# A change to a kernel

A Trainium2 kernel in Tile. Each change is traced through the code before it is run; then its result is given, and at the end why.

## The inputs

From the reference program:

~~~python
D_MODEL = 1024
BATCH = 1
SEQ = 256
DEPTH = 4
N_MIXERS = 3
EPS = 1e-6
N_GLA = (DEPTH + 2) // 3
N_SGU = (DEPTH + 1) // 3
N_FOX = DEPTH // 3
GLA_HEADS = 4
GLA_DK = D_MODEL // (2 * GLA_HEADS)
GLA_DV = D_MODEL // GLA_HEADS
GLA_KD = GLA_HEADS * GLA_DK
GLA_VD = GLA_HEADS * GLA_DV
GLA_RANK = 16
GLA_NORMALIZER = 16.0
GLA_CHUNK = 64
GLA_IN = 2 * GLA_KD + 2 * GLA_VD + GLA_RANK
SGU_WIDTH = D_MODEL
SGU_GROUPS = 4
SGU_GDIM = SGU_WIDTH // SGU_GROUPS
SGU_CHUNK = 128
SGU_IN = 3 * SGU_WIDTH
FOX_HEADS = 16
FOX_DH = 64
FOX_AD = FOX_HEADS * FOX_DH
FOX_BLOCK = 128
FOX_IN = 4 * FOX_AD + FOX_HEADS
FORGET_BIAS_INIT = 2.0
DEPTH_2 = 1
D_CONV = D_MODEL
CONV_WIDTH = 3
HEAD_DIM = 64
HEADS_PER_GROUP = 8
DILATED_GROUPS = ((128, 1), (512, 4), (2048, 16))
N_ATTN_HEADS = HEADS_PER_GROUP * len(DILATED_GROUPS)
D_ATTN = N_ATTN_HEADS * HEAD_DIM
D_ATTN_OUT = HEADS_PER_GROUP * HEAD_DIM
BLOCK = 128
ROT_DIM = HEAD_DIM // 4
ROPE_THETA = 500000.0
PEER_HEADS = 8
def setup_inputs(seed=0):
    out = dict(first_inputs(seed))
    for name, value in second_inputs(seed + 1).items():
        if name != "x":
            out[name + "_2"] = value
    return out
def setup_inputs(seed=0):
    import zlib
    import numpy as np
    out = dict(_drawn_inputs(seed))
    spreads = {}
    factors = {'fox_b_f': 2.865,
     'norm_mix_2': 15.166,
     'gate_bias_2': 33.517,
     'norm_ffn_2': 112.72,
     'final_norm_2': 185.467,
     'peer_w_query_2': 2.916,
     'peer_sub_keys_2': 2.883,
     'peer_down_2': 3.521,
     'peer_up_2': 2.864,
     'w_attn_out_2': 4.625}
    for name, (base, spread) in spreads.items():
        noise = np.random.default_rng([zlib.crc32(name.encode()), seed]).standard_normal(out[name].shape)
        drawn = base * np.exp(spread * noise) if base else spread * noise
        out[name] = __import__('jax').numpy.asarray(drawn.astype(out[name].dtype))
    for name, factor in factors.items():
        out[name] = (out[name] * factor).astype(out[name].dtype)
    return out
~~~

## The kernel

This version passes the check below. Parts that the changes do not touch are left out, as marked.

~~~python
import math
from contextlib import ExitStack
import numpy as np
import concourse.bass as bass
from concourse import mybir
F32 = mybir.dt.float32
F32R = mybir.dt.float32r
I32 = mybir.dt.int32
U32 = mybir.dt.uint32
AF = mybir.ActivationFunctionType
ALU = mybir.AluOpType
AX = mybir.AxisListType
P = 128
S = 256
D = 1024
KT = D // P
NTB = S // P
EPS = 1e-6
NEG = -1.0e30
CH = 1024
RAW = 4
HIGH = 6
LEAD = 5
# ... lines 24 to 29 stand in the diff
COLS = {}
def _layout():
    o = 0
    for name, n in [("g_pre", 32), ("g_post", 32), ("b_mod", 96), ("c", 8), ("b_a", 8),
                    ("g_head", 16), ("gate_bias", 16), ("conv_w", 24), ("norm_mix", 8),
                    ("norm_ffn", 8), ("g_q", 1), ("g_k", 1), ("b_f", 1)]:
        COLS[name] = o
        o += n
    return o
NCOLS = _layout()
def build(nc, tc, I, out, dbg=None):
    with ExitStack() as ctx:
        ctx.enter_context(tc.manual_schedule())
# ... lines 43 to 54 stand in the diff
    tt = nc.vector.tensor_tensor
    ts = nc.vector.tensor_scalar
    stt = nc.vector.scalar_tensor_tensor
    mm = nc.tensor.matmul
    def pj():
        return ps_j.tile([P, 512], F32, tag="pj", name="pj")
    def pm():
        return ps_m.tile([P, 512], F32, tag="pm", name="pm")
    def flat(ap):
        return ap.rearrange("p a b -> p (a b)")
    tasks, later = [], []
    def add(gen, to=tasks):
        to.append(gen)
    def tick():
        for g in list(tasks):
            try:
                next(g)
            except StopIteration:
                tasks.remove(g)
        tick_later()
    def drain():
        while tasks:
            tick()
    def tick_later():
        for g in list(later):
            try:
                next(g)
            except StopIteration:
                later.remove(g)
        return bool(later)
# ... lines 85 to 96 stand in the diff
        nc.gpsimd.memset(r, 0.0)
    rows_i = [0]
    def col(name, i=0, n=1):
        o = COLS[name] + i
        return cols[:, o:o + n]
    sc = const.tile([P, KT], F32, name="sc")
    act(sc, col("c", 0, 8), AF.Silu)
    LN_EXP, EXP_TANH, SILU_SIN = "natural_log_exp_and_others", "exp_and_others", "silu_and_others"
    warm = nc.scalar.preload_act_table_set
    warm(LN_EXP)
    plan = []
    def plan_fm(t, n, nk=KT):
        plan.extend((t[c], nk) for c in range(n))
    def plan_tm(t, n):
        plan.extend((t[g, c], 2) for g in range(n) for c in range(4))
    for l in range(4):
        if l in (0, 3):
            j = l // 3
            plan_tm(I["gla_v"][j], 2)
            plan_fm(I["gla_qk"][j], 8)
            plan_fm(I["gla_z"][j], 8)
            plan_fm(I["gla_out"][j], 8)
        elif l == 1:
            plan_tm(I["sgu_v"], 2)
            plan_fm(I["sgu_uz"], 16)
            plan_fm(I["sgu_out"], 8)
        else:
            plan_tm(I["fox_qkv"], 6)
            plan_fm(I["fox_z"], 8)
            plan_fm(I["fox_out"], 8)
    plan_tm(I["hyb_qkv"], 9)
    plan_fm(I["hyb_fm"], 40)
    plan_fm(I["hyb_conv"], 8)
    plan_fm(I["hyb_attn"], 4, 4)
    plan_fm(I["hyb_out"], 8)
    first_query = len(plan)
    plan_fm(I["w_query"], 16)
    raw, parts = {}, {}
    nxt_w = [0]
    def w_load(i):
        if i < len(plan):
            raw[i] = wpool.tile([P, CH], F32, tag="wr", name="wr")
            nc.sync.dma_start(raw[i], plan[i][0])
    def w_split(i):
        if i >= len(plan):
            return
        w = raw.pop(i)
        wh = spool.tile([P, CH], F32R, tag="wh", name="wh")
        wl = spool.tile([P, CH], F32R, tag="wl", name="wl")
        act(wh, w, AF.Copy)
        c = POOL_COLS if i < first_query else 0
        if c:
            nc.gpsimd.tensor_tensor(wl[:, 0:c], w[:, 0:c], wh[:, 0:c].bitcast(F32), op=ALU.subtract)
        tt(wl[:, c:], w[:, c:], wh[:, c:].bitcast(F32), op=ALU.subtract)
        a = plan[i][1]
        parts[i] = (wh.rearrange("p (a b) -> p a b", a=a), wl.rearrange("p (a b) -> p a b", a=a))
        w_load(i + RAW)
    held = []
    def w_next(hold=False):
        i = nxt_w[0]
        nxt_w[0] += 1
        if hold:
            held.append(i + LEAD)
        else:
            w_split(i + LEAD)
        return parts.pop(i)
    def w_late():
        while held:
            w_split(held.pop(0))
    mods = {}
    mctx = ExitStack()
    mpool = mctx.enter_context(tc.tile_pool(name="mpool", bufs=3))
# ... lines 169 to 175 left out
    def m_load(i):
        if i < len(mchunks):
            l, part, kt = mchunks[i]
            if i < MFIRST and i % 2:
                mraw[i] = wpool.tile([P, D], F32, tag="wr", name="wm")
            else:
                mraw[i] = mpool.tile([P, D], F32, tag="wmod", name="wmod")
            nc.sync.dma_start(mraw[i], I["w_mod"][l, part, kt])
    def m_step():
# ... lines 185 to 189 left out
        w = mraw.pop(i)
        if kt == 0:
            mods[l, part, "acc"] = mpool.tile([P, D], F32, tag="macc", name="macc", bufs=2)
        acc = mods[l, part, "acc"]
        if i >= MFIRST:
            m_load(i + 2)
        if kt == 0:
            ts(acc, w, sc[:, 0:1], None, op0=ALU.mult)
        else:
            stt(acc, w, sc[:, kt:kt + 1], acc, op0=ALU.mult, op1=ALU.add)
        if kt == KT - 1:
            add(m_cols(l, part), later)
    def m_cols(l, part):
        acc = mods.pop((l, part, "acc"))
        mc = tiny.tile([P, 8], F32, tag=f"modc{part}", name="modc", bufs=2)
        mods[l, part] = mc
        for _ in range(0 if part == SHIFT else 3):
            yield
        p = pm()
        for g in range(2):
            mm(p[32 * g:32 * g + 32, :], ones[:, 0:32], acc[:, g * 512:(g + 1) * 512], start=True, stop=True)
        yield
        R = next_rows()
        act(R[0:64], p[0:64], AF.Copy)
        yield
        pc = pm()
        pcv = pc.rearrange("p (t g) -> p t g", g=P)
        for t in range(4):
            nc.tensor.transpose(pcv[:, t, 0:64], R[0:64, t * P:(t + 1) * P], ident[0:64, 0:64])
        tt(mc.rearrange("p (g t) -> p t g", t=4), pc.rearrange("p (t g r) -> p t g r", g=4, r=32)[:, :, 0:2, 0],
           col("b_mod", l * 24 + part * 8, 8).rearrange("p (g t) -> p t g", t=4), op=ALU.add)
        if part == SCALE:
            stt(mc, mc, 1.0, col("g_pre", l * 8, 8), op0=ALU.add, op1=ALU.mult)
        elif part == GATE:
            tt(mc, mc, col("g_post", l * 8, 8), op=ALU.mult)
    def mod_steps(per_tick):
        for n in per_tick:
            for _ in range(n):
# ... lines 228 to 232 left out
    def rsqrt(ss, n, scale, tag):
        v = tiny.tile([P, n], F32, tag=f"rv{tag}", name="rv")
        ts(v, ss, scale, EPS, op0=ALU.mult, op1=ALU.add)
        return power(v, n, tag)
    def power(v, n, tag):
        r = tiny.tile([P, n], F32, tag=f"rr{tag}", name="rr")
        nc.gpsimd.tensor_tensor(r, v, mhalf[:, 0:n], op=ALU.pow)
        return r
    def rowsum(p, g, sq, first, last):
        mm(p[32 * g:32 * g + 32, 0:S], ones[:, 0:32], sq, start=first, stop=last)
    def rows_to_cols(p, n):
        h = 32 * n
        R = next_rows()
        act(R[0:h, 0:S], p[0:h, 0:S], AF.Copy)
        pc = pm()
        pcv = pc[:, 0:2 * P].rearrange("p (t g) -> p t g", g=P)
        for tb in range(NTB):
            nc.tensor.transpose(pcv[:, tb, 0:h], R[0:h, tb * P:(tb + 1) * P], ident[0:h, 0:h])
        return pcv
    def bcast_rows(p, o, c0, c1):
        for tb, c in ((0, c0), (1, c1)):
            nc.tensor.transpose(p[:, o + tb * P:o + (tb + 1) * P], c.to_broadcast([P, P]), ident)
    def split(src, H, L):
        act(H, src, AF.Copy)
        tt(L, src, H.bitcast(F32), op=ALU.subtract)
    def new_h(full):
        h = npool.tile([P, KT, S], F32, tag="h", name="h") if full else None
        return h, npool.tile([P, KT, S], F32R, tag="hH", name="hH"), npool.tile([P, KT, S], F32R, tag="hL", name="hL")
    def make_h(rb, A, B, hs, before=None):
        h, hH, hL = hs
# ... lines 263 to 293 left out
    def proj_fm(n, H, L, consume, nk=KT, per_block=False, hold=False):
        nb = KT // nk
        for b in range(n * nb):
            if b % nb == 0:
                wh, wl = w_next(hold=hold and b == n * nb - 1)
# ... lines 299 to 312 left out
    def proj_tm(n, H, L, consume):
        for gi in range(n):
            ps = [pj() for _ in range(NTB)]
            for c in range(4):
                wh, wl = w_next()
# ... lines 318 to 355 left out
        tt(a, a, r1, op=ALU.mult)
        ms = tiny.tile([P, 2], F32, tag="s0", name="s0")
        tt(ms, a, s0[0], op=ALU.add)
# ... lines 359 to 375 left out
    def log_sigmoid(dst, raw_, bias, lp, shape, np_=P):
# ... lines 377 to 379 left out
        act(t1, t1, AF.Exp, scale=-1.0)
# ... lines 381 to 383 left out
        act(t1, t1, AF.Ln, bias=one_c[:np_])
        yield
        tt(dst, dst, t1, op=ALU.subtract)
    def gated(o, oH, oL, hH, hL, zt, ready, tanh=False):
        zs = {}
        def gate():
            last = None
            for b in range(KT):
# ... lines 392 to 397 left out
                last = b
# ... lines 399 to 410 left out
        proj_fm(8, hH, hL, c_z, per_block=True)
    def gla(l, hs, lp, nA, nB, nF):
        j = l // 3
        h, hH, hL = hs
# ... lines 415 to 433 left out
        def decay():
# ... lines 435 to 443 left out
            raws = []
            for hp in range(2):
                pl = pm()
                for m in range(2):
                    hd = hp * 2 + m
# ... lines 449 to 477 left out
        def c_q(c, p):
            stt(flat(q[:, 2 * c:2 * c + 2]), p, float(P) ** -0.5, flat(eq[0][:, 2 * c:2 * c + 2]),
                op0=ALU.mult, op1=ALU.mult)
# ... lines 481 to 503 left out
        def outs(hd):
# ... lines 505 to 507 left out
            for d in range(2):
                f0 = hd * 256 + d * P
                po = p[:, d * S:(d + 1) * S]
# ... lines 511 to 518 left out
        def mix():
# ... lines 520 to 538 left out
            for hp in range(2):
                rb = pm()
                for m in range(2):
                    hd = 2 * hp + m
# ... lines 543 to 552 left out
        gated(o, oH, oL, hH, hL, lp.tile([P, KT, S], F32, name="zt"), ready)
        drain()
        return out_proj(oH, oL, lp.tile([P, KT, S], F32, tag="v", name="pr"), l, nA, nB, nF)
    def sgu(l, hs, lp, nA, nB, nF):
        h, hH, hL = hs
# ... lines 558 to 574 left out
        def ln():
# ... lines 576 to 579 left out
            for tb in range(NTB):
                ts(v[:, tb], v[:, tb], nm[:, tb:tb + 1], None, op0=ALU.add)
                jk = lp.tile([P, D], F32, tag="jk", name="jk")
# ... lines 583 to 611 left out
        gated(u, oH, oL, hH, hL, lp.tile([P, KT, S], F32, name="zt"), ready)
        drain()
        return out_proj(oH, oL, lp.tile([P, KT, S], F32, tag="v", name="pr"), l, nA, nB, nF)
    def transpose_blocks(src, dst, nblk, scale, done=None):
# ... lines 616 to 631 left out
    def fox(l, hs, lp, nA, nB, nF):
        h, hH, hL = hs
# ... lines 634 to 682 left out
        def pair(blk):
            ps = [pm(), pm()]
# ... lines 685 to 692 left out
            for e in range(2):
# ... lines 694 to 700 left out
                for i, (_, o0, n) in enumerate(SP):
                    act(pr[:, o0:o0 + n], pr[:, o0:o0 + n], AF.Exp, scale=0.125, bias=st[:, 2 + i:3 + i],
                        accum_out=st[:, 4 + i:5 + i])
# ... lines 704 to 723 left out
            po = pm()
            for kb, o0, n in ((0, 0, S), (1, P, P)):
                for e in range(2):
                    hd = 2 * blk + e
# ... lines 728 to 741 left out
        gated(o, oH, oL, hH, hL, npool.tile([P, KT, S], F32, tag="h", name="zt"), ready, tanh=True)
        drain()
        return out_proj(oH, oL, lp.tile([P, KT, S], F32, tag="qkT", name="pr"), l, nA, nB, nF)
    def hybrid(hs):
        h, hH, hL = hs
        with tc.tile_pool(name="hyb", bufs=1) as lp:
# ... lines 748 to 775 left out
            def rotary(half):
                for tb in range(NTB):
# ... lines 778 to 782 left out
                    tt(w1[:, 0], t1, cs, op=ALU.mult)
                    tt(w1[:, 1], t2, sn, op=ALU.mult)
                    tt(w1[:, 2], t2, cs, op=ALU.mult)
                    tt(w1[:, 3], t1, sn, op=ALU.mult)
                    tt(t1, w1[:, 0], w1[:, 1], op=ALU.subtract)
                    tt(t2, w1[:, 2], w1[:, 3], op=ALU.add)
                    yield
                yield from transpose_blocks(qk[:, :, half * 1536:(half + 1) * 1536],
                                            qkT[:, 12 * half:12 * half + 12], 12, None)
            def mask():
                for _ in range(8):
                    yield
                nc.scalar.dma_start(msk, I["hyb_mask"])
            add(mask())
            add(angles())
            proj_tm(3, hH, hL, c_qk)
            add(rotary(0))
            proj_tm(3, hH, hL, lambda g, tb, p: c_qk(g + 3, tb, p))
# ... lines 801 to 803 left out
            proj_tm(3, hH, hL, c_v)
            aHL = npool.tile([P, 2, 4, S], F32R, tag="h", name="aHL")
            aH, aL = aHL[:, 0], aHL[:, 1]
            QB = ((0, 384), (384, 768))
            def pair(blk):
                prt = lp.tile([P, 2, 1152], F32, tag="prh", name="prh", bufs=2)
                prs = [prt[:, 0], prt[:, 1]]
                st = tiny.tile([P, 2, 2, 4], F32, tag="sth", name="sth")
                for g in range(3):
                    b = g * 4 + blk
                    ps = [pm(), pm()]
                    for o0, q0, n in ((0, 0, P), (P, P, S)):
                        for e in range(2):
                            rs = slice(e * 64, e * 64 + 64)
                            mm(ps[e][:, o0:o0 + n], qkT[rs, b, q0:q0 + P], qkT[rs, 12 + b, 0:n], start=True, stop=True)
                    for e in range(2):
                        for i, (o0, n, d0) in enumerate(((0, P, g * P), (P, S, 384 + g * S))):
                            nc.vector.tensor_tensor_reduce(out=prs[e][:, d0:d0 + n], in0=ps[e][:, o0:o0 + n],
                                                           in1=msk[:, d0:d0 + n], scale=1.0, scalar=-3.0e38,
                                                           op0=ALU.add, op1=ALU.max, accum_out=st[:, e, i, g:g + 1])
                    yield
                mx = tiny.tile([P, 2, 2], F32, tag="mxh", name="mxh")
                ls = tiny.tile([P, 2, 2], F32, tag="lsh", name="lsh")
                nc.vector.tensor_reduce(mx, st[:, :, :, 0:3], axis=AX.X, op=ALU.max)
                ts(mx, mx, -0.125, None, op0=ALU.mult)
                for e in range(2):
                    for i, (o0, n) in enumerate(QB):
                        act(prs[e][:, o0:o0 + n], prs[e][:, o0:o0 + n], AF.Exp, scale=0.125, bias=mx[:, e, i:i + 1],
                            accum_out=ls[:, e, i:i + 1])
                yield
                nc.vector.reciprocal(ls, ls)
                for e in range(2):
                    for i, (o0, n) in enumerate(QB):
                        ts(prs[e][:, o0:o0 + n], prs[e][:, o0:o0 + n], ls[:, e, i:i + 1], None, op0=ALU.mult)
                yield
                po = pm()
                def pv(g, pT):
                    for kb, o0, n in ((0, 0, S), (1, P, P)):
                        for e in range(2):
                            hd = g * 8 + 2 * blk + e
                            mm(po[e * 64:(e + 1) * 64, o0:o0 + n], v[:, kb, hd * 64:(hd + 1) * 64],
                               pT[e][:, kb * S:kb * S + n], start=(g == 0 and kb == 0), stop=(g == 2 and kb == 1))
                last = None
                for g in range(3):
                    pT = []
                    for e in range(2):
                        pt = pm()
                        nc.tensor.transpose(pt[:, 0:P], prs[e][:, g * P:(g + 1) * P], ident)
                        for kb in range(2):
                            o0 = 384 + g * S + kb * P
                            nc.tensor.transpose(pt[:, (1 + kb) * P:(2 + kb) * P], prs[e][:, o0:o0 + P], ident)
                        t = lp.tile([P, 384], F32, tag="pT", name="pT", bufs=4)
                        if e:
                            act(t, pt[:, 0:384], AF.Copy)
                        else:
                            nc.vector.tensor_copy(t, pt[:, 0:384])
                        pT.append(t)
                    if last is not None:
                        pv(g - 1, last)
                    last = pT
                    yield
                pv(2, last)
                split(po[:, 0:S], aH[:, blk], aL[:, blk])
# ... lines 867 to 870 left out
            def c_c(c, p):
                act(bcx[:, 2 * c:2 * c + 2], p.rearrange("p (a b) -> p a b", a=2), AF.Copy)
            def c_x(c, p):
                tt(z[:, 2 * c:2 * c + 2, 2:2 + S], bcx[:, 2 * c:2 * c + 2],
                   p.rearrange("p (a b) -> p a b", a=2), op=ALU.mult)
            def conv():
                for i in range(KT):
                    d = bcx[:, i]
                    ts(d, z[:, i, 0:S], col("conv_w", i), None, op0=ALU.mult)
                    stt(d, z[:, i, 1:S + 1], col("conv_w", 8 + i), d, op0=ALU.mult, op1=ALU.add)
                    stt(d, z[:, i, 2:S + 2], col("conv_w", 16 + i), d, op0=ALU.mult, op1=ALU.add)
                    if i % 2:
                        yield
            def pairs():
                for blk in range(4):
                    add(pair(blk))
                    for _ in range(5):
                        yield
            add(pairs())
            proj_fm(8, hH, hL, c_c)
            proj_fm(8, hH, hL, c_x)
            add(conv())
            gt = [None]
            def c_g(c, p):
                if c == 0:
                    gt[0] = lp.tile([P, 16, S], F32, tag="big24b", name="gt")
                for m in range(2):
                    i = 2 * c + m
                    act(gt[0][:, i], p[:, m * S:(m + 1) * S], AF.Sigmoid, bias=col("gate_bias", i))
            yt = {}
            def c_b(c, p):
                sl = slice(2 * c, 2 * c + 2)
                tt(bcx[:, sl], bcx[:, sl], p.rearrange("p (a b) -> p a b", a=2), op=ALU.mult)
            def y_split():
                yt["H"] = lp.tile([P, KT, S], F32R, tag="v", name="yH")
                yt["L"] = lp.tile([P, KT, S], F32R, tag="prh", name="yL", bufs=2)
                for c in range(4):
                    sl = slice(2 * c, 2 * c + 2)
                    split(bcx[:, sl], yt["H"][:, sl], yt["L"][:, sl])
                    yield
            proj_fm(8, hH, hL, c_b)
            drain()
            add(y_split())
            proj_fm(16, hH, hL, c_g)
            def c_yc(c, p):
                d = flat(gt[0][:, 2 * c:2 * c + 2])
                tt(d, d, p, op=ALU.mult)
            gH = npool.tile([P, KT, S], F32R, tag="hH", name="gH")
            gL = npool.tile([P, KT, S], F32R, tag="hL", name="gL")
            def c_ya(c, p):
                d = flat(gt[0][:, 8 + 2 * c:10 + 2 * c])
                e = flat(gt[0][:, 2 * c:2 * c + 2])
                tt(d, d, p, op=ALU.mult)
                tt(e, e, d, op=ALU.add)
                split(e, flat(gH[:, 2 * c:2 * c + 2]), flat(gL[:, 2 * c:2 * c + 2]))
            proj_fm(8, yt["H"], yt["L"], c_yc)
            proj_fm(4, aH, aL, c_ya, nk=4)
            pss = pm()
            def sums(i, sq):
                yield
                rowsum(pss, 0, sq[:, 0], i == 0, i == KT - 1)
            def c_o(i, p):
                tt(xT[:, i], xT[:, i], p, op=ALU.add)
                sq = work.tile([P, 3, S], F32, tag="sq", name="sq", bufs=2)
                act(sq[:, 0], xT[:, i], AF.Square)
                add(sums(i, sq))
            proj_fm(8, gH, gL, c_o, per_block=True)
            drain()
            st = rows_to_cols(pss, 1)
            r = rsqrt(st[:, :, 0], 2, 1.0 / D, "b")
            rb = pm()
            bcast_rows(rb, 0, r[:, 0:1], r[:, 1:2])
            hs2 = new_h(True)
            make_h(rb[:, 0:S], col("norm_ffn", 0, 8), None, hs2)
# ... lines 945 to 1096 stand in the diff
        m_load(i)
        if i == 3:
            nc.sync.dma_start(ident, I["ident"])
            nc.sync.dma_start(xT, I["x"])
            nc.sync.dma_start(tri, I["tri"])
    hs = new_h(True)
    h, hH, hL = hs
    def start():
        pss = pm()
        for kt in range(KT):
            sq = work.tile([P, 3, S], F32, tag="sq", name="sq", bufs=2)
            act(sq[:, 0], xT[:, kt], AF.Square)
            rowsum(pss, 0, sq[:, 0], kt == 0, kt == KT - 1)
        yield
        st = rows_to_cols(pss, 1)
        s0[0] = tiny.tile([P, 2], F32, tag="s0", name="s0")
        ts(s0[0], st[:, :, 0], 1.0 / D, EPS, op0=ALU.mult, op1=ALU.add)
        r0 = power(s0[0], 2, "b")
        yield
        rb0 = pm()
        bcast_rows(rb0, 0, r0[:, 0:1], r0[:, 1:2])
        while nxt_m[0] < MFIRST:
            yield
        for kt in range(KT):
            stt(h[:, kt], xT[:, kt], mods[0, SCALE][:, kt:kt + 1], rb0[:, 0:S], op0=ALU.mult, op1=ALU.mult)
# ... lines 1122 to 1135 left out
    while tick_later():
        pass
    B0 = mods[0, SHIFT]
    for kt in range(KT):
        act(hH[:, kt], h[:, kt], AF.Identity, bias=B0[:, kt:kt + 1])
        stt(hL[:, kt], h[:, kt], B0[:, kt:kt + 1], hH[:, kt].bitcast(F32), op0=ALU.add, op1=ALU.subtract)
        if kt in (2, 5):
            w_split(1 + kt // 2)
    for kt in range(KT):
        act(h[:, kt], h[:, kt], AF.Identity, bias=B0[:, kt:kt + 1])
    for c in range(4, LEAD):
        w_split(c)
    for l in range(4):
# ... lines 1149 to 1152 left out
        with tc.tile_pool(name=f"L{l}", bufs=1) as lp:
            hs = (gla, sgu, fox, gla)[l](l, hs, lp, nA, nB, l in (1, 2))
        if dbg == l:
            dump()
            mctx.close()
            return
    mctx.close()
# ... lines 1160 to 1163 left out
    peer(hs)
def layouts(inp):
    g = {k: np.asarray(v) for k, v in inp.items()}
    f32 = np.float32
    def colv(v):
        return v.reshape(-1, P).T
    def fm(w, nk=KT):
        k, n = w.shape
        c = CH // nk
        return np.ascontiguousarray(w.reshape(nk, P, n // c, c).transpose(2, 1, 0, 3).reshape(n // c, P, CH))
    def tm(w):
        k, n = w.shape
        return np.ascontiguousarray(w.reshape(4, 2, P, n // 512, 512).transpose(3, 0, 2, 1, 4).reshape(n // 512, 4, P, CH))
    d = {}
    cols = np.zeros((P, NCOLS), f32)
    def put(name, a):
        cols[:, COLS[name]:COLS[name] + a.shape[1]] = a
# ... lines 1181 to 1190 left out
    put("g_q", np.concatenate([g["fox_g_q"][0]] * 2)[:, None])
    put("g_k", np.concatenate([g["fox_g_k"][0]] * 2)[:, None])
    cols[:16, COLS["b_f"]] = g["fox_b_f"][0]
    d["cols"] = cols
    d["x"] = np.ascontiguousarray(g["x"].reshape(S, KT, P).transpose(2, 1, 0))
    d["ident"] = np.eye(P, dtype=f32)
    t = np.arange(P)
    lo = (t[None, :] >= t[:, None]).astype(f32)
    d["tri"] = np.concatenate([lo, np.ones((P, P), f32), lo], axis=1)
    cz = np.where(t[:, None] >= t[None, :], 0.0, NEG).astype(f32)
    d["fox_mask"] = np.concatenate([cz, np.zeros((P, P), f32), cz], axis=1)
    i = np.arange(S)[:, None]
    jj = np.arange(S)[None, :]
    hm = []
    for win, dil in ((128, 1), (512, 4), (2048, 16)):
        ok = (i >= jj) & ((i - jj) % dil == 0) & (i - jj <= win)
        hm.append(np.where(ok, 0.0, NEG).astype(f32))
    d["hyb_mask"] = np.ascontiguousarray(np.concatenate([m[:P, :P] for m in hm] + [m[P:] for m in hm], axis=1))
    d["w_mod"] = np.ascontiguousarray(g["w_mod"].reshape(4, KT, P, 3, D).transpose(0, 3, 1, 2, 4))
    wi = g["gla_w_in"]
    d["gla_qk"] = np.stack([fm(w[:, 0:1024]) for w in wi])
    d["gla_z"] = np.stack([fm(w[:, 2048:3072]) for w in wi])
    d["gla_v"] = np.stack([tm(w[:, 1024:2048]) for w in wi])
    al = np.zeros((2, P, KT, 32), f32)
    al[..., :16] = wi[:, :, 3072:].reshape(2, KT, P, 16).transpose(0, 2, 1, 3)
    d["gla_al"] = al
    a2 = np.zeros((2, 4, 32, 512), f32)
    a2[:, :, :16] = g["gla_w_a2"][:, None]
    d["gla_a2"] = a2.reshape(2, P, 512)
    d["gla_out"] = np.stack([fm(w) for w in g["gla_w_out"]])
    w = g["sgu_w_in"][0]
    d["sgu_uz"] = fm(np.concatenate([w[:, 0:1024], w[:, 2048:3072]], axis=1))
    d["sgu_v"] = tm(w[:, 1024:2048])
    d["sgu_ws"] = np.ascontiguousarray(g["sgu_w_s"][0].transpose(2, 0, 1))
    d["sgu_bs"] = np.ascontiguousarray(g["sgu_b_s"])
    d["sgu_lng"] = np.ascontiguousarray(g["sgu_ln_g"][0])
    d["sgu_lnb"] = np.ascontiguousarray(g["sgu_ln_b"][0])
    d["sgu_out"] = fm(g["sgu_w_out"][0])
    w = g["fox_w_in"][0]
    d["fox_qkv"] = tm(w[:, 0:3072])
    d["fox_z"] = fm(w[:, 3072:4096])
    d["fox_f"] = np.ascontiguousarray(w[:, 4096:].reshape(KT, P, 16).transpose(1, 0, 2))
    d["fox_out"] = fm(g["fox_w_out"][0])
    d["pos"] = np.ascontiguousarray(g["positions_2"].reshape(NTB, P).T)
    half = 8
    d["inv_freq"] = (500000.0 ** (-np.arange(half, dtype=np.float32) * (2.0 / 16))).astype(f32)
    w = g["w_in_2"][0]
    d["hyb_qkv"] = tm(w[:, 3072:3072 + 4608])
    d["hyb_fm"] = fm(np.concatenate([w[:, 1024:2048], w[:, 2048:3072], w[:, 0:1024], w[:, 7680:]], axis=1))
    d["hyb_conv"] = fm(g["w_conv_out_2"][0])
    d["hyb_attn"] = fm(g["w_attn_out_2"][0], nk=4)
    d["hyb_out"] = fm(g["w_out_2"][0])
    d["w_query"] = fm(g["peer_w_query_2"][0])
    d["sub_keys"] = np.ascontiguousarray(g["peer_sub_keys_2"][0].reshape(16, P, P).transpose(2, 0, 1))
# ... lines 1245 to 1251 stand in the diff
    import concourse.tile as _tile
    from concourse.bass_utils import run_bass_kernel_spmd as _run
    nc = _bacc.Bacc("TRN2", target_bir_lowering=False, num_devices=1)
    arrays = layouts(inputs)
    I = {k: nc.dram_tensor(f"in_{k}", a.shape, mybir.dt.from_np(a.dtype), kind="ExternalInput").ap()
         for k, a in arrays.items()}
    out = nc.dram_tensor("out_0", (S, D), F32, kind="ExternalOutput").ap()
    with _tile.TileContext(nc) as tc:
        build(nc, tc, I, out)
    r = _run(nc, [{f"in_{k}": a for k, a in arrays.items()}], core_ids=[0])
    return r.results[0]["out_0"].reshape(1, S, D)
~~~

## The check

Each version is built for the chip and then run in the instruction-level simulator with its race detector on. The run must end, and the outputs must be finite and agree with the reference within bounds. A version can fail by a data race, a semaphore race, a deadlock, NaN or inf, wrong values, a read of memory that it has not written, or a refusal by the build. The simulator fills memory that was never written with NaN and refuses most reads of bytes that still belong to an earlier tile. Tile gives a tile its slot at its first write; tiles of one tag take their slots in the order in which the code first writes them, while other ready work may be reordered; a deadlock over slots is found when the kernel is built.

## Change 1, to the kernel above

~~~diff
--- before.py
+++ after.py
@@ -24,6 +24,9 @@
 PJ = 3
 POOL_COLS = 768
 ROWS = 6
+S4 = 6
+UP_POOL = 512
+DENSE = (6, 6)
 BIG = 12582912.0
 PI32 = 3.1415925
 TWO_PI = (6.28125, 0.0019350051879882812, 3.019916050561733e-07)
@@ -43,12 +46,14 @@
         _build(ctx, nc, tc, I, out, dbg)
 def _build(ctx, nc, tc, I, out, dbg):
     PS = bass.MemoryType.PSUM
-    const = ctx.enter_context(tc.tile_pool(name="const", bufs=1))
-    wpool = ctx.enter_context(tc.tile_pool(name="wpool", bufs=RAW))
-    spool = ctx.enter_context(tc.tile_pool(name="spool", bufs=HIGH))
-    npool = ctx.enter_context(tc.tile_pool(name="npool", bufs=1))
-    work = ctx.enter_context(tc.tile_pool(name="work", bufs=2))
+    keep = ctx.enter_context(tc.tile_pool(name="keep", bufs=1))
     tiny = ctx.enter_context(tc.tile_pool(name="tiny", bufs=4))
+    wctx = ctx.enter_context(ExitStack())
+    const = wctx.enter_context(tc.tile_pool(name="const", bufs=1))
+    wpool = wctx.enter_context(tc.tile_pool(name="wpool", bufs=RAW))
+    spool = wctx.enter_context(tc.tile_pool(name="spool", bufs=HIGH))
+    npool = wctx.enter_context(tc.tile_pool(name="npool", bufs=1))
+    work = wctx.enter_context(tc.tile_pool(name="work", bufs=2))
     ps_j = ctx.enter_context(tc.tile_pool(name="ps_j", bufs=PJ, space=PS))
     ps_m = ctx.enter_context(tc.tile_pool(name="ps_m", bufs=8 - PJ, space=PS))
     act = nc.scalar.activation
@@ -85,12 +90,12 @@
     cols = const.tile([P, NCOLS], F32, name="cols")
     nc.sync.dma_start(cols, I["cols"])
     xT = const.tile([P, KT, S], F32, name="xT")
-    ident = const.tile([P, P], F32, name="ident")
+    ident = keep.tile([P, P], F32, name="ident")
     tri = const.tile([P, 384], F32, name="tri")
     ones = const.tile([P, 256], F32, name="ones")
     nc.vector.memset(ones, 1.0)
     one_c = ones[:, 0:1]
-    mhalf = const.tile([P, 16], F32, name="mhalf")
+    mhalf = keep.tile([P, 16], F32, name="mhalf")
     nc.vector.memset(mhalf, -0.5)
     rows2 = [const.tile([P, 512], F32, name=f"rows{i}") for i in range(2)]
     for r in rows2:
@@ -945,152 +950,270 @@
             return hs2
     def peer(hs):
         h, hH, hL = hs
-        with tc.tile_pool(name="peer", bufs=1) as lp, tc.tile_pool(name="rows", bufs=ROWS) as rows, \
-                tc.tile_pool(name="rt", bufs=2) as rt:
-            skT = lp.tile([P, 16, P], F32, name="skT")
-            nc.sync.dma_start(skT, I["sub_keys"])
-            io16 = lp.tile([P, 16], F32, name="io16")
-            nc.sync.dma_start(io16, I["iota16"].partition_broadcast(P))
-            fn = lp.tile([P, D], F32, name="fn")
-            nc.sync.dma_start(fn, I["final_norm"].partition_broadcast(P))
-            u = lp.tile([P, NTB, D], F32, name="u_tm")
-            xt = lp.tile([P, NTB, D], F32, name="x_tm")
-            def to_tm(src, dst):
-                for tb in range(NTB):
-                    for g in range(2):
-                        p = pm()
-                        for m in range(4):
-                            nc.tensor.transpose(p[:, m * P:(m + 1) * P],
-                                                src[:, g * 4 + m, tb * P:(tb + 1) * P], ident)
-                        act(dst[:, tb, g * 512:(g + 1) * 512], p, AF.Copy)
-            s_all = lp.tile([P, 8, NTB, 256], F32, name="s_all")
-            def c_q(hd, p):
-                q = rt.tile([P, 512], F32, tag="q", name="q")
-                act(q, p, AF.Copy)
-                ps = pm()
-                for tb in range(NTB):
-                    for c in range(2):
-                        o = tb * 256 + c * P
-                        mm(ps[:, o:o + P], q[:, c * S + tb * P:c * S + (tb + 1) * P], skT[:, hd * 2 + c],
-                           start=True, stop=True)
-                act(flat(s_all[:, hd]), ps, AF.Copy)
-            def route(tb, hd, res):
-                v = rt.tile([P, 2, 16], F32, tag="v", name="v")
-                ix = rt.tile([P, 2, 16], U32, tag="ix", name="ix")
-                fi = rt.tile([P, 2, 16], F32, tag="fi", name="fi")
-                scr = rt.tile([P, 256], F32, tag="scr", name="scr")
+        with ExitStack() as pctx:
+            _peer(pctx, h, hH, hL)
+    def _peer(pctx, h, hH, hL):
+        lp = pctx.enter_context(tc.tile_pool(name="peer", bufs=1, side="right"))
+        rows = pctx.enter_context(tc.tile_pool(name="rows", bufs=ROWS, side="right"))
+        rctx = pctx.enter_context(ExitStack())
+        rt = rctx.enter_context(tc.tile_pool(name="rt", bufs=2, side="right"))
+        skT = rt.tile([P, 16, P], F32, name="skT", bufs=1)
+        nc.sync.dma_start(skT, I["sub_keys"])
+        iota = lp.tile([P, P], F32, name="iota")
+        nc.sync.dma_start(iota, I["iota"].partition_broadcast(P))
+        u = lp.tile([P, NTB, D], F32, name="u_tm")
+        y = lp.tile([P, NTB, D], F32, name="y")
+        def to_tm(src, dst):
+            for tb in range(NTB):
+                for g in range(2):
+                    p = pm()
+                    for m in range(4):
+                        nc.tensor.transpose(p[:, m * P:(m + 1) * P],
+                                            src[:, g * 4 + m, tb * P:(tb + 1) * P], ident)
+                    act(dst[:, tb, g * 512:(g + 1) * 512], p, AF.Copy)
+        s_all = rt.tile([P, 8, NTB, 256], F32, name="s_all", bufs=1)
+        def c_q(hd, p):
+            q = rt.tile([P, 512], F32, tag="q", name="q")
+            act(q, p, AF.Copy)
+            ps = pm()
+            for tb in range(NTB):
                 for c in range(2):
-                    yield from top16(s_all[:, hd, tb, c * P:(c + 1) * P], v[:, c], ix[:, c], scr[:, c * P:(c + 1) * P])
-                nc.vector.tensor_copy(fi, ix)
-                cand = rt.tile([P, 16, 16], F32, tag="cand", name="cand")
-                tt(cand, v[:, 0, :, None].to_broadcast([P, 16, 16]), v[:, 1:2, :].to_broadcast([P, 16, 16]), op=ALU.add)
+                    o = tb * 256 + c * P
+                    mm(ps[:, o:o + P], q[:, c * S + tb * P:c * S + (tb + 1) * P], skT[:, hd * 2 + c],
+                       start=True, stop=True)
+            act(flat(s_all[:, hd]), ps, AF.Copy)
+        ij_tm = [lp.tile([P, 2, P], F32, name=f"ij{tb}") for tb in range(NTB)]
+        w_tm = [lp.tile([P, P], F32, name=f"w{tb}") for tb in range(NTB)]
+        def route(tb, hd, res):
+            v = rt.tile([P, 2, 16], F32, tag="v", name="v")
+            ix = rt.tile([P, 2, 16], U32, tag="ix", name="ix")
+            fi = rt.tile([P, 2, 16], F32, tag="fi", name="fi")
+            scr = rt.tile([P, 256], F32, tag="scr", name="scr")
+            for c in range(2):
+                yield from top16(s_all[:, hd, tb, c * P:(c + 1) * P], v[:, c], ix[:, c], scr[:, c * P:(c + 1) * P])
+            nc.vector.tensor_copy(fi, ix)
+            cand = rt.tile([P, 16, 16], F32, tag="cand", name="cand")
+            tt(cand, v[:, 0, :, None].to_broadcast([P, 16, 16]), v[:, 1:2, :].to_broadcast([P, 16, 16]), op=ALU.add)
+            yield
+            bv = rt.tile([P, 16], F32, tag="bv", name="bv")
+            bp = rt.tile([P, 16], U32, tag="bp", name="bp")
+            yield from top16(flat(cand), bv, bp, scr)
+            ab = rt.tile([P, 2, 16], U32, tag="ab", name="ab")
+            ts(ab[:, 0], bp, 4, None, op0=ALU.logical_shift_right)
+            ts(ab[:, 1], bp, 15, None, op0=ALU.bitwise_and)
+            abf = rt.tile([P, 2, 16], F32, tag="abf", name="abf")
+            nc.vector.tensor_copy(abf, ab)
+            yield
+            if hd < DENSE[tb]:
+                ij = ij_tm[tb][:, :, hd * 16:(hd + 1) * 16]
+            else:
+                ij = rt.tile([P, 2, 16], F32, tag="ij", name="ij")
+            for c in range(2):
+                sel = rt.tile([P, 16, 16], F32, tag="cand", name="sel")
+                tt(sel, abf[:, c, :, None].to_broadcast([P, 16, 16]),
+                   iota[:, None, 0:16].to_broadcast([P, 16, 16]), op=ALU.is_equal)
+                tt(sel, sel, fi[:, c:c + 1, :].to_broadcast([P, 16, 16]), op=ALU.mult)
+                nc.vector.tensor_reduce(ij[:, c], sel, axis=AX.X, op=ALU.add)
                 yield
-                bv = rt.tile([P, 16], F32, tag="bv", name="bv")
-                bp = rt.tile([P, 16], U32, tag="bp", name="bp")
-                yield from top16(flat(cand), bv, bp, scr)
-                ab = rt.tile([P, 2, 16], U32, tag="ab", name="ab")
-                ts(ab[:, 0], bp, 4, None, op0=ALU.logical_shift_right)
-                ts(ab[:, 1], bp, 15, None, op0=ALU.bitwise_and)
-                abf = rt.tile([P, 2, 16], F32, tag="abf", name="abf")
-                nc.vector.tensor_copy(abf, ab)
+            idx = lp.tile([P, 16], I32, tag="idx", name="idx", bufs=6)
+            stt(idx, ij[:, 0], 128.0, ij[:, 1], op0=ALU.mult, op1=ALU.add)
+            nb = rt.tile([P, 2], F32, tag="nb", name="nb")
+            ts(nb[:, 0:1], bv[:, 0:1], -1.0, None, op0=ALU.mult)
+            g = lp.tile([P, 16], F32, tag="g", name="g", bufs=6)
+            act(g, bv, AF.Exp, bias=nb[:, 0:1], accum_out=nb[:, 1:2])
+            yield
+            nc.vector.reciprocal(nb[:, 1:2], nb[:, 1:2])
+            ts(g, g, nb[:, 1:2], None, op0=ALU.mult)
+            res.extend((idx, g))
+        def top16(vals, v, ix, scr):
+            nc.vector.max(v[:, 0:8], vals)
+            nc.vector.max_index(ix[:, 0:8], v[:, 0:8], vals)
+            yield
+            nc.vector.match_replace(scr, v[:, 0:8], vals, -3.0e38)
+            nc.vector.max(v[:, 8:16], scr)
+            nc.vector.max_index(ix[:, 8:16], v[:, 8:16], scr)
+            yield
+        def gather(table, idx, s):
+            t = rows.tile([P, D], F32, tag="row", name="row")
+            nc.gpsimd.indirect_dma_start(out=t, out_offset=None, in_=I[table],
+                                         in_offset=bass.IndirectOffsetOnAxis(ap=idx[:, s:s + 1], axis=0))
+            return t
+        def down(tb, idx, a, s):
+            t = gather("down", idx, s)
+            stt(t, t, 1.0, u[:, tb], op0=ALU.mult, op1=ALU.mult, accum_out=a[:, s:s + 1])
+        def up(tb, idx, w, s):
+            t = gather("up", idx, s)
+            stt(y[:, tb], t, w[:, s:s + 1], y[:, tb], op0=ALU.mult, op1=ALU.add)
+        def transposed(src, n, name):
+            k = src.shape[-1]
+            p = pj()
+            nc.tensor.transpose(p[0:k, 0:P], src, ident)
+            d = lp.tile([P, P], F32, tag=name, name=name, bufs=n)
+            act(d[0:k], p[0:k, 0:P], AF.Copy)
+            return d
+        def spread(tb, W, ijT, wT):
+            K = DENSE[tb] * 16
+            for g in range(P // 8):
+                EJ = s4.tile([P, 8, P], F32, tag="s4", name="EJ")
+                nc.gpsimd.tensor_tensor(EJ[0:K], iota[0:K, None, :].to_broadcast([K, 8, P]),
+                                        ijT[1][0:K, g * 8:g * 8 + 8, None].to_broadcast([K, 8, P]), op=ALU.subtract)
+                act(EJ[0:K], EJ[0:K], AF.Square)
+                act(EJ[0:K], EJ[0:K], AF.Relu, scale=-1.0, bias=1.0)
+                EI = s4.tile([P, 8, P], F32, tag="s4", name="EI")
                 yield
-                sel = rt.tile([P, 16, 16], F32, tag="cand", name="sel")
-                ij = rt.tile([P, 2, 16], F32, tag="ij", name="ij")
-                for c in range(2):
-                    tt(sel, abf[:, c, :, None].to_broadcast([P, 16, 16]),
-                       io16[:, None, :].to_broadcast([P, 16, 16]), op=ALU.is_equal)
-                    tt(sel, sel, fi[:, c:c + 1, :].to_broadcast([P, 16, 16]), op=ALU.mult)
-                    nc.vector.tensor_reduce(ij[:, c], sel, axis=AX.X, op=ALU.add)
-                    yield
-                idx = rt.tile([P, 16], I32, tag="idx", name="idx", bufs=4)
-                stt(idx, ij[:, 0], 128.0, ij[:, 1], op0=ALU.mult, op1=ALU.add)
-                nb = rt.tile([P, 2], F32, tag="nb", name="nb")
-                ts(nb[:, 0:1], bv[:, 0:1], -1.0, None, op0=ALU.mult)
-                g = rt.tile([P, 16], F32, tag="g", name="g", bufs=4)
-                act(g, bv, AF.Exp, bias=nb[:, 0:1], accum_out=nb[:, 1:2])
-                yield
-                nc.vector.reciprocal(nb[:, 1:2], nb[:, 1:2])
-                ts(g, g, nb[:, 1:2], None, op0=ALU.mult)
-                res.extend((idx, g))
-            def top16(vals, v, ix, scr):
-                nc.vector.max(v[:, 0:8], vals)
-                nc.vector.max_index(ix[:, 0:8], v[:, 0:8], vals)
-                yield
-                nc.vector.match_replace(scr, v[:, 0:8], vals, -3.0e38)
-                nc.vector.max(v[:, 8:16], scr)
-                nc.vector.max_index(ix[:, 8:16], v[:, 8:16], scr)
-                yield
-            def gather(table, idx, s):
-                t = rows.tile([P, D], F32, tag="row", name="row")
-                nc.gpsimd.indirect_dma_start(out=t, out_offset=None, in_=I[table],
-                                             in_offset=bass.IndirectOffsetOnAxis(ap=idx[:, s:s + 1], axis=0))
-                return t
-            def down(tb, idx, a, s):
-                t = gather("down", idx, s)
-                jk = rt.tile([P, D], F32, tag="jk", name="jk", bufs=1)
-                stt(jk, t, 1.0, u[:, tb], op0=ALU.mult, op1=ALU.mult, accum_out=a[:, s:s + 1])
-            def up(po, idx, w, s, first, last):
-                t = gather("up", idx, s)
-                dg = rt.tile([P, P], F32, tag="dg", name="dg", bufs=3)
-                act(dg, ident, AF.Copy, scale=w[:, s:s + 1])
-                for n in range(2):
-                    mm(po[n], dg, t[:, n * 512:(n + 1) * 512], start=first, stop=last)
-            def finish(tb, po):
-                y = lp.tile([P, D], F32, tag="y", name="y")
-                jk = rt.tile([P, D], F32, tag="jk", name="jk", bufs=1)
-                ssv = tiny.tile([P, 1], F32, tag="ssv", name="ssv")
-                for n in range(2):
-                    tt(y[:, n * 512:(n + 1) * 512], po[n], xt[:, tb, n * 512:(n + 1) * 512], op=ALU.add)
-                act(jk, y, AF.Square, accum_out=ssv)
-                r = rsqrt(ssv, 1, 1.0 / D, "f")
-                stt(y, y, r[:, 0:1], fn, op0=ALU.mult, op1=ALU.mult)
-                nc.sync.dma_start(out[tb * P:(tb + 1) * P, :], y)
-            units = [(tb, hd) for tb in range(NTB) for hd in range(8)]
-            routed = {}
-            acc = {}
-            def q_head(hd):
+                for k in range(8):
+                    t = g * 8 + k
+                    ts(EI[0:K, k], iota[0:K], ijT[0][0:K, t:t + 1], wT[0:K, t:t + 1], op0=ALU.is_equal, op1=ALU.mult)
+                    if k % 2:
+                        yield
+                for k in range(0, 8, 4):
+                    p = pj()
+                    for m in range(4):
+                        mm(p[:, m * P:(m + 1) * P], EJ[0:K, k + m], EI[0:K, k + m], start=True, stop=True)
+                    act(flat(W[:, g * 8 + k:g * 8 + k + 4]), p, AF.Copy)
+                    yield
+        unitsA = [(tb, hd) for tb in range(NTB) for hd in range(DENSE[tb])]
+        unitsB = [(tb, hd) for tb in range(NTB) for hd in range(DENSE[tb], 8)]
+        units = unitsA + unitsB
+        routed = {}
+        heads = [0]
+        def q_head():
+            hd = heads[0]
+            if hd < 8:
+                heads[0] += 1
                 proj_fm(2, hH, hL, lambda c, p: c_q(hd, p))
-            q_head(0)
-            to_tm(h, u)
-            routed[0] = []
-            for _ in route(*units[0], routed[0]):
-                pass
+        q_head()
+        to_tm(h, u)
+        routed[0] = []
+        for _ in route(*units[0], routed[0]):
+            pass
+        to_route = [1]
+        def routes(ahead):
+            while to_route[0] < len(units):
+                i = to_route[0]
+                to_route[0] += 1
+                res = []
+                yield from route(*units[i], res)
+                routed[i] = res
+        router = routes(1)
+        side = []
+        def turn():
+            for g in list(side):
+                if next(g, True):
+                    side.remove(g)
+        W, ijT, wT = [None] * NTB, [None] * NTB, [None] * NTB
+        def weight(i, a, w):
+            act(w, a, AF.Gelu)
+            tt(w, w, routed[i][1], op=ALU.mult)
+        for i, (tb, hd) in enumerate(unitsA):
+            if i < 7:
+                q_head()
+            if i == 0:
+                to_tm(xT, y)
+            if i == DENSE[0] - 1:
+                q_head()
+            if i == DENSE[0]:
+                wctx.close()
+                s4 = pctx.enter_context(tc.tile_pool(name="s4", bufs=S4))
+                W[0] = pctx.enter_context(tc.tile_pool(name="W0", bufs=1)).tile([P, P, P], F32, name="W0")
+                ijT[0] = [transposed(ij_tm[0][:, c, 0:DENSE[0] * 16], 2, f"ijT{c}") for c in range(2)]
+                wT[0] = transposed(w_tm[0][:, 0:DENSE[0] * 16], 2, "wT")
+                side.append(spread(0, W[0], ijT[0], wT[0]))
+            while i not in routed:
+                next(router)
+            idx, g = routed[i]
+            a = lp.tile([P, 16], F32, tag="a", name="a", bufs=2)
+            for s in range(16):
+                down(tb, idx, a, s)
+                if s >= 2:
+                    next(router, None)
+                turn()
+            weight(i, a, w_tm[tb][:, hd * 16:(hd + 1) * 16])
+        for _ in router:
+            pass
+        while side:
+            turn()
+        rctx.close()
+        W[1] = pctx.enter_context(tc.tile_pool(name="W1", bufs=1)).tile([P, P, P], F32, name="W1")
+        ijT[1] = [transposed(ij_tm[1][:, c, 0:DENSE[1] * 16], 2, f"ijT{c}") for c in range(2)]
+        wT[1] = transposed(w_tm[1][:, 0:DENSE[1] * 16], 2, "wT")
+        def tail():
             pend = None
-            for i in range(len(units) + 1):
-                if i + 1 < 8:
-                    q_head(i + 1)
-                if i == 0:
-                    to_tm(xT, xt)
-                nxt = None
+            for i in range(len(unitsA), len(units) + 1):
                 if i < len(units):
                     tb, hd = units[i]
-                    idx, g = routed.pop(i)
-                    a = rt.tile([P, 16], F32, tag="a", name="a")
-                if i + 1 < len(units):
-                    routed[i + 1] = []
-                    nxt = route(*units[i + 1], routed[i + 1])
-                if pend is not None:
-                    (ptb, phd), pidx, pw = pend
-                    if phd == 0:
-                        acc[ptb] = [pm(), pm()]
+                    idx, g = routed[i]
+                    a = lp.tile([P, 16], F32, tag="a", name="a", bufs=2)
                 for s in range(16):
                     if i < len(units):
                         down(tb, idx, a, s)
+                        yield
                     if pend is not None:
-                        up(acc[ptb], pidx, pw, s, phd == 0 and s == 0, phd == 7 and s == 15)
-                    if nxt is not None and s >= 2:
-                        next(nxt, None)
-                if nxt is not None:
-                    for _ in nxt:
-                        pass
-                if pend is not None and phd == 7:
-                    finish(ptb, acc[ptb])
+                        up(*pend, s)
+                        yield
                 pend = None
                 if i < len(units):
-                    w = rt.tile([P, 16], F32, tag="w", name="w", bufs=3)
-                    act(w, a, AF.Gelu)
-                    tt(w, w, g, op=ALU.mult)
-                    pend = (units[i], idx, w)
+                    w = lp.tile([P, 16], F32, tag="wu", name="wu", bufs=2)
+                    weight(i, a, w)
+                    pend = (tb, idx, w)
+        rest = tail()
+        spreading = spread(1, W[1], ijT[1], wT[1])
+        raws = {}
+        def raw_load(i):
+            if i < P:
+                raws[i] = rows.tile([P, D], F32, tag="row", name="raw")
+                nc.sync.dma_start(raws[i], I["up"][i * P:(i + 1) * P, :])
+        def up_split(i):
+            if i >= P:
+                return
+            t = raws.pop(i)
+            uh = s4.tile([P, D], F32R, tag="s4", name="uh")
+            ul = s4.tile([P, D], F32R, tag="s4", name="ul")
+            act(uh, t, AF.Copy)
+            c = UP_POOL
+            nc.gpsimd.tensor_tensor(ul[:, 0:c], t[:, 0:c], uh[:, 0:c].bitcast(F32), op=ALU.subtract)
+            tt(ul[:, c:], t[:, c:], uh[:, c:].bitcast(F32), op=ALU.subtract)
+            wh = lp.tile([P, S], F32R, tag="wh", name="wh", bufs=2)
+            wl = lp.tile([P, S], F32R, tag="wl", name="wl", bufs=2)
+            for tb in range(NTB):
+                sl = slice(tb * P, (tb + 1) * P)
+                act(wh[:, sl], W[tb][:, :, i], AF.Copy)
+                tt(wl[:, sl], W[tb][:, :, i], wh[:, sl].bitcast(F32), op=ALU.subtract)
+            upp[i] = (uh, ul, wh, wl)
+        upp = {}
+        n = 0
+        for _ in spreading:
+            n += 1
+            if n % 6 == 0:
+                next(rest, None)
+        for i in range(2):
+            raw_load(i)
+        up_split(0)
+        acc = [[pm() for _ in range(2)] for _ in range(NTB)]
+        for i in range(P):
+            raw_load(i + 2)
+            up_split(i + 1)
+            uh, ul, wh, wl = upp.pop(i)
+            for tb in range(NTB):
+                for lw, ru in ((wh, uh), (wh, ul), (wl, uh)):
+                    for m in range(2):
+                        mm(acc[tb][m], lw[:, tb * P:(tb + 1) * P], ru[:, m * 512:(m + 1) * 512],
+                           start=(i == 0 and lw is wh and ru is uh), stop=(i == P - 1 and lw is wl))
+            next(rest, None)
+        for _ in rest:
+            pass
+        fn = rows.tile([P, D], F32, tag="row", name="fn")
+        nc.sync.dma_start(fn, I["final_norm"].partition_broadcast(P))
+        for tb in range(NTB):
+            for m in range(2):
+                yv = y[:, tb, m * 512:(m + 1) * 512]
+                tt(yv, acc[tb][m], yv, op=ALU.add)
+            jk = rows.tile([P, D], F32, tag="row", name="jk")
+            ssv = tiny.tile([P, 1], F32, tag="ssv", name="ssv")
+            act(jk, y[:, tb], AF.Square, accum_out=ssv)
+            r = rsqrt(ssv, 1, 1.0 / D, "f")
+            stt(y[:, tb], y[:, tb], r[:, 0:1], fn, op0=ALU.mult, op1=ALU.mult)
+            nc.sync.dma_start(out[tb * P:(tb + 1) * P, :], y[:, tb])
     def dump():
         nc.sync.dma_start(out, xT)
     for i in range(6):
@@ -1245,7 +1368,7 @@
     d["down"] = np.ascontiguousarray(g["peer_down_2"][0])
     d["up"] = np.ascontiguousarray(g["peer_up_2"][0])
     d["final_norm"] = np.ascontiguousarray(g["final_norm_2"])
-    d["iota16"] = np.arange(16, dtype=f32)
+    d["iota"] = np.arange(P, dtype=f32)
     return d
 def kernel(**inputs):
     import concourse.bacc as _bacc
~~~

### Trace

**Step 1. Hunks in order.**
- Constants: `S4 = 6`, `UP_POOL = 512`, `DENSE = (6, 6)`.
- Pools: new `keep`; `const`, `wpool`, `spool`, `npool`, `work` move under `wctx`, to be closed early.
- `ident` and `mhalf` move to `keep`.
- `_peer`: `peer`, `rows`, `rt` get `side="right"`; `iota` [P,128]; `y` replaces `xt`; heads 0..5 become dense (`ij_tm`, `w_tm`, `spread`, `W0`, `W1`, pool `s4`); heads 6, 7 stay gathered; `idx` and `g` move to `lp` with `bufs=6`; a generator `router`; four `pm` accumulators; `raw`, `fn`, `jk` share tag `row`.
- `layouts`: `iota` = 0..127.

**Step 2. Is anything in `wctx` used after `wctx.close()` (i = 6)?** `q_head()` runs once before the loop (head 0), at i = 0..5 (heads 1..6), and again at `i == DENSE[0] - 1` (head 7). At i = 6 `heads[0]` is 8 and nothing is emitted. `to_tm(h, u)` and `to_tm(xT, y)` come earlier. Later code uses `ident`, `mhalf` (both `keep`) and `tiny`; the Relu bias is the immediate `1.0`, not `one_c`. The weight plan ends with the 16 query chunks. No stale reader remains.

**Step 3. How far does `router` run ahead?** `routes(ahead)` never uses `ahead`; its loop is `while to_route[0] < len(units)`. Yields in one `route`: 2×2 (`top16`), 1 after `cand`, 2 (`top16`), 1 after `abf`, 2 in the `sel` loop, 1 after the Exp: 11. `idx` is written just before yield 11, with `g`. Each unit of the A loop calls `next(router, None)` for s = 2..15: 14 calls. Route k writes `idx` at call 11k and completes at call 11k+1. Unit i needs 11i+1 ≤ 14i, true from i = 1, so `while i not in routed` never spins. The lead grows by 3 calls per unit.

**Step 4. Is `s_all[:, hd]` written before `route` reads it?** Order: units 0..5 = (0, 0..5), 6..11 = (1, 0..5), 12..15 = (0,6), (0,7), (1,6), (1,7). Route k starts at call 11(k−1)+1. In unit i heads 0..i+1 are present.
- Unit 0, calls 1..14: route 1 (head 1) runs to call 11. At call 12 route 1 finishes and route 2 begins, executing `nc.vector.max(v[:, 0:8], vals)` on `s_all[:, 2, 0, 0:128]`.
- Heads projected by then: 0 before the loop, 1 at i = 0. Head 2 is projected by `q_head()` at i = 1.

So in program order, at i = 0, s = 13, `top16` reads `s_all[:, 2, 0, ...]` before `act(flat(s_all[:, hd]), ps, AF.Copy)` for hd = 2 is traced. Calls 13 and 14 continue: `match_replace`/`max` on c = 0, then `max` on c = 1, columns 128..255. The old code drained only route i+1 per unit, after `q_head(i + 1)`; that bound is gone.

**Step 5. Could `q_head` have emitted more than one head?** `proj_fm(2, hH, hL, lambda c, p: c_q(hd, p))` consumes two of the 16 chunks, one head, with `hd` fixed at the call. The body of `proj_fm` is left out; whatever it does, it cannot call `c_q` with hd = 2 before the third `q_head()`. The count of Step 3 is rechecked against the old constant `s >= 2`: 14 calls covered 11 yields plus the closing call, and the surplus two fell on an exhausted generator. Now they fall on the next route, which agrees with Step 4.

**Step 6. What do those bytes hold?** `s_all` is one tile, given its slot at the first write (head 0). Head 2 spans bytes 2×2×256×4 = 4096 to 6143 of it per partition. Tile derives dependencies from trace order, so the early read has no producer, and the later write of head 2 is ordered behind it as write-after-read. The read therefore meets unwritten bytes on every schedule: either the leftover of an earlier tile (the layer pools and `hyb` occupied SBUF before), which the simulator refuses, or NaN fill. The same repeats: route 3 starts at call 23 in unit 1 (calls 15..28, heads ≤ 2); route 4 at call 34 in unit 2 (heads ≤ 3); route 5 at call 45 in unit 3 (calls 43..56, heads ≤ 4); route 6 needs head 0 only.

**Step 7. Do six `idx`/`g` slots deadlock at build?** Allocation k needs k−6 released. In the A loop `idx` k is last read by `down` in unit k; `g` k by `weight` at the end of unit k. Allocation k sits at call 11k, in unit ⌊(11k−1)/14⌋: k = 6 → unit 4, k = 11 → unit 8, k = 12 → unit 9, k = 15 → call 165, unit 11. Needed releases are units 0, 5, 6, 9, all earlier. Units 12..15 hold four slots into `tail`, with no further allocation. No cycle.

**Step 8. Tag `row`, 6 slots.** Main loop: `raw` i+1, i+2 and one gather are live, three of six; each `down`/`up` consumes its row at once. `fn` plus two `jk` at the end make three. Tag `s4`: `EJ`/`EI` [P,8,128] fp32 and `uh`/`ul` [P,1024] are 4 KiB each; `up_split(i + 1)` runs before the matmuls of i, four of six live. `wh`/`wl` with `bufs=2` hold i and i+1 exactly. `cand` tag with 2 slots: `cand` is dead before the second `sel`. All of these fit.

**Step 9. PSUM.** `acc` takes 4 of 5 `pm` banks, each its own tile, `start` only at `i == 0 and lw is wh and ru is uh`, once per bank. `spread` packs four `start=True, stop=True` matmuls in one bank; the Trainium skill, PSUM page, states that `first_mm` clears bits and not data, so non-accumulating column blocks survive. `transposed` writes `p[0:96, 0:128]` and reads the same.

**Step 10. Dense arithmetic.** `EJ` = relu(1 − (iota − j)²) is one-hot on integers; `EI` = (iota == i)·w; `W[j, t, i]` sums over 96 slots. Row `i*128 + j` of `up` matches `idx = ij0*128 + ij1` and `I["up"][i * P:(i + 1) * P]`. `w_tm[0]` columns 0..95 are all written by i = 5; `ij_tm[0]` likewise in trace order. The GpSimd operands are SBUF only. The layout is consistent.

**Step 11. Space.** At i = 6: `W0` 64 KiB, `s4` 24, `rows` 24, `rt` about 8 + 16 + 9, `lp` about 26 → near 172 KiB. After `rctx.close()`: 128 + 24 + 24 + 26 + small ≈ 204 KiB plus `tiny` tags against about 208 usable. `lp` in bytes: iota 512, u 8192, y 8192, ij 2048, w 1024, idx and g 768, a and wu 256, ijT 2048, wT 1024, wh and wl 4096 = 28160. Total 131072 + 49152 + 28160 + keep 576 = 208960 of about 212,800; `tiny`'s tags are partly left out, so the about 3,800 remaining bytes cannot be settled. Before i = 6 the weight pools coexist with `rt`; sizes of `work` tags are left out.

**Step 12. Weighing.** A refusal for space is possible but does not follow from the printed lines. No slot cycle was found. The read of `s_all[:, 2, 0]` at i = 0, s = 13 ahead of its write is certain on every schedule and is the first fault at run time. The forecast is a refused read of unwritten or stale SBUF; NaN surfacing in `max` is the second most likely label.

Verdict before the run: it reads memory that it has not written, or goes out of bounds (chance of passing: 4 in 100).

### Result

The version read memory that it had not written, or went out of bounds.

~~~text
RuntimeError: Attempt to read data for sbuf tensor s_all_9393 (id: 1176) accessed memory that's potentially conflicting with
  - bz_6944 (line 872, 
~~~

## Trying a fix

Step 4 names this fault and Step 6 its symptom: `top16` reads `s_all[:, 2, 0]` before head 2 is projected. The message's tensor `s_all_9393` fits; its bytes still belong to `bz_6944`, whose printed "line 872" is likely inside the left-out hybrid code. The message is cut there.

~~~diff
--- before.py
+++ after.py
@@ -1092,4 +1092,6 @@
             while to_route[0] < len(units):
                 i = to_route[0]
+                while units[i][1] >= heads[0]:
+                    yield
                 to_route[0] += 1
                 res = []
~~~

The router now waits until the unit's head is projected, which covers heads 2 to 5 alike. Unit `i` starts with `heads[0]` at least `min(i + 2, 8)`, so the loop `while i not in routed` cannot spin forever. Routes only move later, so the six `idx` and `g` slots stay sufficient; route 15 ends in the final drain. The build already accepted the space. A later fault in the dense part may still be hidden, and carries most of the risk. Chance of passing: 83 in 100.

The patched version passed the check.

The pass confirms that the wait closes the early read and that no second fault was hidden under it; a chip was not run. It cures the fault: the added `yield` holds route k until its head's write is traced. It gives up some lead, the three spare calls in each of units 0 to 3, and keeps the rest of the change. The printed code shows no other reader ahead of its write.

## Why change 1 failed

The rule comes from the check: most reads of bytes that still belong to an earlier tile are refused, and a slot given at the first write does not fill the slices written later. Before the change, each unit made its own generator `nxt` after `q_head(i + 1)`, so surplus calls met an exhausted generator. By the code a chip would be harmed too (not run): `top16` would pick experts from stale bytes.

The trace in hindsight. Step 4 decided it, on the counts of Step 3; they recount correctly, as do those of Steps 6 and 7.

Step 4's "In unit i heads 0..i+1 are present" fails at unit 5, which already has heads 0..7, and 7 is the last. Step 11's "`lp` about 26" is 28160 bytes, 27.5 KiB, by its own sum. Neither touches the finding.

Step 5 mentioned the left-out body of `proj_fm`, and Step 11 left-out tags. Step 6 left open which earlier tile owned the bytes; the code of `bz` is not printed.

The failing run settles stale bytes over NaN, and that the build accepted the space and found no slot cycle. The patched version's pass bears out that the trace was right to name no second fault.

To carry over. When per-unit generators are merged into one long generator stepped by a fixed number of `next` calls, count its yields against the calls per unit. Check that each slice it reads has its write traced before the call that reaches it.
